# A change to a kernel

A Trainium2 kernel in raw Bass. Each change is traced through the code before it is run; then its result is given, and at the end why.

## The inputs

From the reference program:

~~~python
D_MODEL = 1024
BATCH = 1
SEQ = 1024
DEPTH = 1
DEC_BATCH = 1
DEC_SEQ = 32
PAST_LEN = 512
CHUNK = 64
D_LRU = 1024
N_LRU_BLOCKS = 8
LRU_BLOCK = D_LRU // N_LRU_BLOCKS
CONV_WIDTH = 4
LRU_C = 8.0
N_RET_HEADS = 8
RET_QK_DIM = 128
RET_V_DIM = 128
D_RET_QK = N_RET_HEADS * RET_QK_DIM
D_RET_V = N_RET_HEADS * RET_V_DIM
ROPE_BASE = 10000.0
N_GROUPS = 4
EXPERTS_PER_GROUP = 8
N_EXPERTS = N_GROUPS * EXPERTS_PER_GROUP
TOP_K = 2
D_EXPERT = 512
MOE_BLOCK = 128
EPS = 1e-6
IN_WIDTHS = (D_LRU, D_LRU, D_RET_QK, D_RET_QK, D_RET_V, D_RET_V, D_MODEL, D_MODEL)
D_IN = sum(IN_WIDTHS)
kernel_name = "hybrid_rglru_retention_hmoe_stream_step"
~~~

The reference program's inputs, by name, type and shape:

~~~text
x_prompt: float32 [1, 1024, 1024]
x_sample: float32 [1, 32, 1024]
cache_conv: float32 [1, 1, 3, 1024]
state_lru: float32 [1, 1, 1024]
state_ret: float32 [1, 1, 8, 128, 128]
norm_mix_g: float32 [1, 1024]
w_in: float32 [1, 1024, 8192]
conv_w: float32 [1, 4, 1024]
conv_b: float32 [1, 1024]
lru_wa: float32 [1, 8, 128, 128]
lru_ba: float32 [1, 1024]
lru_wx: float32 [1, 8, 128, 128]
lru_bx: float32 [1, 1024]
lru_lambda: float32 [1, 1024]
ret_gn_g: float32 [1, 1024]
w_lru_o: float32 [1, 1024, 1024]
w_ret_o: float32 [1, 1024, 1024]
w_out: float32 [1, 1024, 1024]
norm_ffn_g: float32 [1, 1024]
w_router_group: float32 [1, 1024, 4]
b_router_group: float32 [1, 4]
w_router_expert: float32 [1, 1024, 32]
b_router_expert: float32 [1, 32]
w_exp_gate: float32 [1, 32, 1024, 512]
w_exp_up: float32 [1, 32, 1024, 512]
w_exp_down: float32 [1, 32, 512, 1024]
norm_final_g: float32 [1024]
~~~

## The kernel

This version passes the check below. Parts that the changes do not touch are left out, as marked.

~~~python
from contextlib import ExitStack
import numpy as np
import concourse.bass as bass
from concourse import mybir
F32 = mybir.dt.float32
F32R = mybir.dt.float32r
U32 = mybir.dt.uint32
I32 = mybir.dt.int32
ALU = mybir.AluOpType
ACT = mybir.ActivationFunctionType
AX = mybir.AxisListType
ds = bass.ds
P = 128
D = 1024
KD = D // P
SEQ = 1024
DEC = 32
PAST = 512
T = SEQ + DEC
NT = SEQ // P
NTILE = NT + 1
CT = 3
CW = T // CT
# ... lines 24 to 29 left out
HEADS = 8
GROUPS = 4
PER_GROUP = 8
E = GROUPS * PER_GROUP
FE = 512
KF = FE // P
CHUNK_W = 4 * FE
SLOTS = 96
ROUT = GROUPS + E
# ... lines 39 to 45 left out
ST_N = 64
# ... lines 47 to 99 left out
class Steps:
    def __init__(self, eng, sem, base=0):
        self.eng, self.sem, self.base, self.n = eng, sem, base, 0
# ... lines 103 to 110 left out
class Mixer:
    def __init__(self, nc, ctx, R):
        self.nc, self.passed = nc, R.passed
        sb = lambda n, s, d=F32: ctx.enter_context(nc.sbuf_tensor(n, s, d))
        sem = lambda n: R.spend(ctx.enter_context(nc.semaphore(f"job_{n}")))
        self.xn_hi = sb("xn_hi", [P, KD, T], F32R)
        self.xn_lo = sb("xn_lo", [P, KD, T], F32R)
        self.u = R.u.rearrange("p (k t) -> p k t", k=KD)
        self.w_raw = [sb(f"w_raw{s}", [P, KD, P]) for s in range(2)]
        self.w_hi = [sb(f"w_hi{s}", [P, KD, P], F32R) for s in range(2)]
        self.w_lo = [sb(f"w_lo{s}", [P, KD, P], F32R) for s in range(2)]
        self.gate = [sb(f"gate{b}", [P, T]) for b in range(2)]
        self.spare = sb("spare", [P, T])
        self.psum = [self.bank_set(ctx, s) for s in range(2)]
        self.raw_in = [sem(f"raw_in{s}") for s in range(2)]
        self.hi_done = [sem(f"hi_done{s}") for s in range(2)]
        self.split_done = [sem(f"split_done{s}") for s in range(2)]
        self.tile_done = [sem(f"tile_done{s}") for s in range(2)]
        self.tile_free = [sem(f"tile_free{s}") for s in range(2)]
    def bank_set(self, ctx, s):
        return [ctx.enter_context(self.nc.psum_tensor(f"job_ps{s}{c}", [P, 512], F32)) for c in range(CT)]
class Jobs:
    def __init__(self, M, before):
        self.M, self.before = M, before
    def load(self, sp, s, turn, src):
        M, turn = self.M, turn + self.before
# ... lines 137 to 139 left out
    def split(self, pool, s, turn):
        M, turn = self.M, turn + self.before
        pool.wait_ge(M.raw_in[s], turn * 16 + 16)
        if not (isinstance(turn, int) and turn == 0):
            wait_alone(pool, M.tile_done[s], turn * CT, M.passed)
        pool.tensor_copy(M.w_hi[s][:], M.w_raw[s][:]).then_inc(M.hi_done[s], 1)
        pool.wait_ge(M.hi_done[s], turn + 1)
        pool.tensor_tensor(M.w_lo[s][:], M.w_raw[s][:], M.w_hi[s][:].bitcast(F32),
                           ALU.subtract).then_inc(M.split_done[s], 1)
    def column(self, pe, s, turn, c, x_hi, x_lo, before_k=lambda k: None):
        M, turn = self.M, turn + self.before
# ... lines 151 to 153 left out
        cols = slice(c * CW, (c + 1) * CW)
        out = M.psum[s][c][:, 0:CW]
        for k in range(KD):
# ... lines 157 to 159 left out
            mm = pe.matmul(out, M.w_lo[s][:, k, :], x_hi[:, k, cols], start=False, stop=(k == KD - 1))
        mm.then_inc(M.tile_done[s], 1)
    def product(self, pe, s, turn, x_hi, x_lo, after=lambda c: None):
# ... lines 163 to 165 left out
    def tile_ready(self, eng, s, turn, c):
        eng.wait_ge(self.M.tile_done[s], (turn + self.before) * CT + c + 1)
    def tile_taken(self, eng, s, turn, c):
        eng.wait_ge(self.M.tile_free[s], (turn + self.before) * CT + c + 1)
    def taken(self, eng, s, turn):
        eng.wait_ge(self.M.tile_free[s], (turn + self.before) * CT + CT)
class Programs:
    def __init__(self, sync, gpsimd, tensor, scalar, vector):
        self.sync, self.gpsimd, self.tensor, self.scalar, self.vector = sync, gpsimd, tensor, scalar, vector
def normalise(nc, keep, A, R, J, following):
    M = J.M
# ... lines 177 to 179 left out
    with ExitStack() as ctx:
        sb = lambda n, s, d=F32: ctx.enter_context(nc.sbuf_tensor(f"nm_{n}", s, d))
        sem = lambda n: R.spend(keep.enter_context(nc.semaphore(f"nm_{n}")))
# ... lines 183 to 185 left out
        ones = sb("ones", [P, 4 * P])
        warm = sb("warm", [P, 2])
        sp_e, sp_s, sp_q, sp_a = (sb(n, [P, 8]) for n in ("sp_e", "sp_s", "sp_q", "sp_a"))
        total = [ctx.enter_context(nc.psum_tensor(f"nm_total{b}", [P, 512], F32)) for b in range(2)]
# ... lines 190 to 197 left out
        cols = lambda c: slice(c * CW, (c + 1) * CW)
# ... lines 199 to 211 left out
    def tensor(pe):
        def sums(c):
            if c == 2:
                pe.wait_ge(rms_done, 1)
            for m, ks in enumerate(PARTS[c]):
                pe.wait_ge(sq_done, PARTS_BEFORE[c] + m + 1)
                for k in range(ks.start, ks.stop):
                    mm = pe.matmul(total[c % 2][:, 0:CW], ones[:, 0:P], sq[c % 2][:, k, :],
                                   start=(k == 0), stop=(k == KD - 1))
            mm.then_inc(summed, 1)
        def column(s, c):
# ... lines 223 to 229 left out
            for m, ks in enumerate(HALVES):
                pe.wait_ge(lo_done, 2 * c + m + 1)
                for k in range(ks.start, ks.stop):
                    mm = pe.matmul(out, M.w_hi[s][:, k, :], M.xn_lo[:, k, cols(c)], start=False, stop=(k == KD - 1))
# ... lines 234 to 245 left out
    def scalar(act):
# ... lines 247 to 266 left out
        def weights(s):
            act.wait_ge(M.raw_in[s], 16)
            act.activation(M.w_hi[s][:], M.w_raw[s][:], ACT.Copy).then_inc(M.hi_done[s], 1)
# ... lines 270 to 282 left out
    def vector(dve):
# ... lines 284 to 306 left out
        def weights(s):
            dve.wait_ge(M.hi_done[s], 1)
            dve.tensor_tensor(M.w_lo[s][:], M.w_raw[s][:], M.w_hi[s][:].bitcast(F32),
                              ALU.subtract).then_inc(M.split_done[s], 1)
# ... lines 311 to 328 left out
def lru(nc, keep, A, R, J, following):
    M = J.M
    with ExitStack() as ctx:
        sb = lambda n, s, d=F32: ctx.enter_context(nc.sbuf_tensor(n, s, d))
        sem = lambda n: R.spend(keep.enter_context(nc.semaphore(f"lru_{n}")))
        psum = M.psum
# ... lines 335 to 363 left out
        LATE = 2
# ... lines 365 to 384 left out
    def tensor(pe):
        def gates(n, c):
            if c == 0:
                pe.wait_ge(wg_in, n * 32 + 32)
                pe.wait_ge(xc_done, n + 1)
            for g in range(2):
                if n or c:
                    pe.wait_ge(gate_free[g], n * CT + c)
                pe.matmul(pg[g][:, 0:CG], wg[:, g, :], xc[:, c * CG:(c + 1) * CG],
                          start=True, stop=True).then_inc(gate_done, 1)
        for n in range(KD):
            if n:
                J.product(pe, 1, n, M.xn_hi, M.xn_lo, lambda c: gates(n - 1, 2) if n <= LATE and c == 0 else None)
            if n < LATE:
                J.product(pe, 0, n + 1, M.xn_hi, M.xn_lo, lambda c: gates(n, c - 1) if c else None)
            elif n < LAST:
                J.product(pe, 0, n + 1, M.xn_hi, M.xn_lo, lambda c: gates(n, c))
        for c in range(CT):
            gates(LAST, c)
        J.product(pe, 0, KD, M.xn_hi, M.xn_lo)
    def scalar(act):
# ... lines 406 to 424 left out
        def sigmoids(n):
            for c in range(CT):
                for g, (dst, bias) in enumerate(((r, PR_BA), (ig[n % 2], PR_BX))):
                    act.wait_ge(gate_done, n * (2 * CT) + 2 * c + g + 1)
                    act.activation(dst[:, c * CG:(c + 1) * CG], pg[g][:, 0:CG], ACT.Sigmoid,
                                   bias=R.par[:, n + bias:n + bias + 1]).then_inc(gate_free[g], 1)
# ... lines 431 to 448 left out
    def vector(dve):
        stage = R.stage[:].rearrange("p (j n) -> p j n", n=KD)
        def conv(n):
            st = Steps(dve, conv_step, n * CONV_STEPS)
            J.taken(dve, 0, n)
            if n:
                dve.wait_ge(gate_done, n * (2 * CT))
# ... lines 456 to 467 left out
        def mult(n):
# ... lines 469 to 472 left out
            dve.wait_ge(gate_free[1], n * CT + CT)
# ... lines 474 to 478 left out
        def scan(n):
# ... lines 480 to 492 left out
            dve.tensor_tensor(M.u[:, n, SEQ:T], gl[n % 2][:, SEQ:T], hs[:, S0:XC], ALU.mult).then_inc(u_done, 1)
# ... lines 494 to 508 left out
        if k == 0:
            dve.wait_ge(u_done, KD)
    p = Programs(sync, gpsimd, tensor, scalar, vector)
# ... lines 512 to 518 stand in the diff
        sem = lambda n: R.spend(keep.enter_context(nc.semaphore(f"{tag}_{n}")))
        psum = M.psum
        u_hi = sb("u_hi", [P, KD, T], F32R)
        u_lo = sb("u_lo", [P, KD, T], F32R)
        sg, old = M.gate, M.spare
        u_hi_done = sem("u_hi_done")
        u_split = sem("u_split")
        m_done = sem("m_done")
        m_step = sem("m_step")
        m_stored = [sem(f"m_stored{b}") for b in range(2)]
        old_in = sem("old_in")
        w_gate = A["w_in"][0][:, gate_col * D:(gate_col + 1) * D]
        w_out = A[w_out_name][0]
    def all_stored(eng):
        for b in range(2):
            eng.wait_ge(m_stored[b], 16 * KD // 2)
    gate_at = lambda j: (1, j - 1) if j else (0, 0)
    out_at = lambda j: (0, j + 1) if j < KD - 1 or following else (1, KD - 1)
    def sync(sp):
# ... lines 538 to 542 left out
        def load_out(j):
            J.load(sp, *out_at(j), w_out[:, j * P:(j + 1) * P])
# ... lines 545 to 550 left out
        if entry:
            entry(sp)
        load_old(0)
# ... lines 554 to 563 stand in the diff
                load_old(j + 1)
    def gpsimd(pool):
        for j in range(KD):
            J.split(pool, *out_at(j))
            if j + 2 < KD:
                J.split(pool, *gate_at(j + 2))
            elif following:
                J.split(pool, 1, j + 1)
    def tensor(pe):
        def split_of(k):
            pe.wait_ge(u_split, k + 1)
        for c in range(CT):
            J.column(pe, *gate_at(1), c, M.xn_hi, M.xn_lo, before_k=lambda k: pe_between(pe, c, k))
        for j in range(KD):
            J.column(pe, *out_at(j), 0, u_hi, u_lo, before_k=split_of if j == 0 else lambda k: None)
            for c in range(1, CT):
                J.column(pe, *out_at(j), c, u_hi, u_lo)
            if j + 2 < KD:
# ... lines 582 to 587 stand in the diff
                act.wait_ge(m_stored[j % 2], 16 * (j // 2))
            s, turn = gate_at(j)
            for c in range(CT):
                J.tile_ready(act, s, turn, c)
                act.activation(sg[j % 2][:, c * CW:(c + 1) * CW], psum[s][c][:, 0:CW],
                               ACT.Sigmoid).then_inc(M.tile_free[s], 1)
        sigmoid(0)
        before.after_first_gate(act)
        for k in range(KD):
            before.u_hi_free(act, k)
# ... lines 598 to 603 stand in the diff
            dve.wait_ge(u_hi_done, k + 1)
            dve.tensor_tensor(u_lo[:, k, :], M.u[:, k, :], u_hi[:, k, :].bitcast(F32),
                              ALU.subtract).then_inc(u_split, 1)
    def vector(dve):
        u_lo_part(dve, before.late_k)
        for j in range(KD):
            m = sg[j % 2]
            s, turn = out_at(j)
            for c in range(CT):
                cols = slice(c * CW, (c + 1) * CW)
                J.tile_taken(dve, *gate_at(j), c if gate_at(j)[0] != s else CT - 1)
                J.tile_ready(dve, s, turn, c)
                dve.tensor_tensor(m[:, cols], psum[s][c][:, 0:CW], m[:, cols], ALU.mult).then_inc(M.tile_free[s], 1)
                J.tile_taken(dve, s, turn, c)
                if src is None:
                    dve.sem_inc(m_done, 1)
                    continue
# ... lines 621 to 630 stand in the diff
    FIRST = ORDER[5:8] + ORDER[9:14:2] + ORDER[14:]
    LAST = ORDER[0:5] + ORDER[8:13:2]
    def __init__(self, nc, ctx, keep, R):
        self.passed = R.passed
        self.bank = [ctx.enter_context(nc.psum_tensor(f"ret_turn{b}", [P, 4, P], F32)) for b in range(2)]
        self.free = [R.spend(keep.enter_context(nc.semaphore(f"ret_turn_free{b}"))) for b in range(2)]
        self.done = {s: R.spend(keep.enter_context(nc.semaphore(f"ret_{s}_done"))) for s in ("sc", "o", "vt", "ot", "kt", "kv")}
    def at(self, kind, h, stage, c):
        in_loop, bank_of = ({place: i % 2 for i, place in enumerate(some)}
                            for some in (self.ORDER, self.LAST if kind == "last" else self.ORDER))
        places = {"first": self.FIRST, "loop": self.ORDER, "last": self.LAST}
# ... lines 642 to 644 left out
        before = sum(bank_of[p] == bank for p in mine[:mine.index((stage, c))])
        if kind != "first":
            before += used(self.FIRST)
            before = (h - 1) * used(self.ORDER) + before
        return bank, before
    def claim(self, pe, kind, h, stage, c):
        b, before = self.at(kind, h, stage, c)
        if not (isinstance(before, int) and before == 0):
            wait_alone(pe, self.free[b], before, self.passed)
# ... lines 654 to 658 left out
    def taken(self, eng, kind, h, stage, c):
        b, before = self.at(kind, h, stage, c)
        wait_alone(eng, self.free[b], before + 1, self.passed)
def tiles_of(c):
    return range(4 * c, 4 * c + 4) if c < 2 else [NT]
def retention(nc, keep, A, R, J, out_prompt, out_sample, following, earlier):
    M = J.M
    with ExitStack() as ctx:
        sb = lambda n, s, d=F32: ctx.enter_context(nc.sbuf_tensor(f"ret_{n}", s, d))
        sem = lambda n: R.spend(keep.enter_context(nc.semaphore(f"ret_{n}")))
        psum = M.psum
# ... lines 670 to 703 left out
        cols = lambda t: slice(t * P, (t + 1) * P) if t < NT else slice(SEQ, T)
        rows = lambda t: P if t < NT else DEC
# ... lines 706 to 835 left out
    def last_turned(pe, c, k):
# ... lines 837 to 840 left out
    def deviation(act, head):
        act.wait_ge(centred, (head + 1) * NTILE)
        act.activation(sd[:], mv[:, :, 1:2].rearrange("p t o -> p (t o)"), ACT.Sqrt,
                       bias=R.eps[:]).then_inc(sd_out, 1)
    def scalar(act):
        def take(s, turn, dst, func, after=lambda c: None):
# ... lines 847 to 850 left out
        def step_of(kind, h):
# ... lines 852 to 858 left out
            def earlier(stage, steps=3):
# ... lines 860 to 918 left out
        def gated(kind, step, head, before=lambda c: None):
# ... lines 920 to 1001 left out
    def u_hi_free(act, k):
        if k == 0:
            act.wait_ge(turns.done["o"], HEADS * 3)
        if k == KD - 1:
            act.wait_ge(u_done, HEADS * 3)
    def u_lo_free(dve, k):
        if k == 0:
            dve.wait_ge(stored, 32 * HEADS)
    def spare_free(sp):
        earlier.all_stored(sp)
        sp.wait_ge(u_done, HEADS * 3)
    def all_stored(sp):
        sp.wait_ge(stored, 32 * HEADS)
    p = Programs(sync, gpsimd, tensor, scalar, vector)
    p.after_first_gate, p.u_hi_free, p.u_lo_free = after_first_gate, u_hi_free, u_lo_free
    p.last_turned, p.spare_free, p.all_stored, p.late_k = last_turned, spare_free, all_stored, range(5, KD)
    return p
EARLY, LATE = slice(0, 6), slice(6, NTILE)
class Router:
    def __init__(self, nc, ctx, R, H):
        sb = lambda n, s, d=F32: ctx.enter_context(nc.sbuf_tensor(f"rt_{n}", s, d))
        sem = lambda n: ctx.enter_context(nc.semaphore(f"rt_{n}"))
# ... lines 1024 to 1042 left out
        took = sb("took", [P, NTILE, E])
        before = sb("before", [P, NTILE + 1, E])
        tmp = picked[:].rearrange("p t g j -> p t (g j)")
        rank = [sb(f"rank{k}", [P, NTILE]) for k in range(2)]
# ... lines 1047 to 1057 stand in the diff
        pst = bank[0:ST_N, (NTILE + 3) * E:(NTILE + 3) * E + P]
        step = sem("step")
        g_in = sem("g_in")
        d_in = sem("d_in")
# ... lines 1062 to 1080 left out
        def choose(dve, ts):
# ... lines 1082 to 1092 left out
            dve.tensor_tensor(g_exp[:, ts], g, wide(g_max, GROUPS, ts), ALU.subtract).then_inc(g_in, 1)
# ... lines 1094 to 1119 left out
            dve.tensor_tensor(ratio[:, ts], v[1][:, ts], v[0][:, ts], ALU.subtract).then_inc(d_in, 1)
# ... lines 1121 to 1136 left out
        def vector(dve):
            choose(dve, LATE)
            place(dve, LATE)
            weigh_gates(dve, st)
            dve.wait_ge(slots_turned, 1)
            st.did(dve.tensor_scalar(slot_none[:], self.pm, 0.5, NOWHERE, ALU.is_lt, ALU.mult))
            st.link(dve.tensor_copy(slot_f[:], self.pm))
            st.link(dve.scalar_tensor_tensor(out=slot_f[:], in0=slot_f[:], scalar=-1.0, in1=slot_none[:],
                                             op0=ALU.add, op1=ALU.add))
            for k in range(2):
                dve.tensor_copy(H.row[k][:], slot_f[:, Chunks.ID[k]:Chunks.ID[k] + 1]).then_inc(self.first_rows, 1)
            dve.tensor_copy(H.slots[:], slot_f[:]).then_inc(self.slots_done, 1)
            self.steps = st
# ... lines 1150 to 1181 left out
        def sample_rows(dve, last_two):
# ... lines 1183 to 1186 left out
            for k, e in enumerate(last_two):
                dve.tensor_copy(self.sample_row[k][:], slot_none[:, e:e + 1]).then_inc(self.sample_rows_done, 1)
            st.link(dve.memset(slot_none[:, 0:1], NOWHERE))
            dve.tensor_copy(self.no_row[:], slot_none[:, 0:1]).then_inc(self.sample_rows_done, 1)
        self.sample_rows = sample_rows
        def stage_out(act):
            act.wait_ge(st_turned, 1)
            act.activation(H.small[:], pst, ACT.Copy).then_inc(self.st_out, 1)
        self.stage_out = stage_out
        def scalar(act):
            act.wait_ge(g_in, 2)
            act.activation(g_exp[:], g_exp[:], ACT.Exp).then_inc(exp_out, 1)
            act.wait_ge(d_in, 2)
            act.activation(ratio[:], ratio[:], ACT.Exp).then_inc(exp_out, 1)
        def scalar_weights(act):
            act.wait_ge(w_turned, 1)
            act.activation(H.w_slot[:], pw, ACT.Copy).then_inc(self.weights_out, 1)
            act.wait_ge(self.weights_out, 1)
        def tensor_weights(pe):
            for k in range(2):
                pe.wait_ge(hw_done, k + 1)
                for t in range(NTILE):
                    n = P if t < NT else DEC
                    mm = pe.matmul(pw, in_slot[k][0:n, t, :].bitcast(F32), self.hw[k][0:n, t, :],
                                   start=(k == 0 and t == 0), stop=(k == 1 and t == NT))
            mm.then_inc(w_turned, 1)
# ... lines 1213 to 1219 left out
        def slots_of(pe, ts, k):
            for t in range(ts.start, ts.stop):
                n = P if t < NT else DEC
                mm = pe.matmul(self.pm, in_slot[k][0:n, t, :], ids[k][0:n, t, :],
# ... lines 1224 to 1228 left out
        def tensor(pe):
            pe.wait_ge(in_slot_done, 2)
            pe.transpose(pst, R.stage[:], R.ident[:]).then_inc(st_turned, 1)
            pe.wait_ge(self.st_out, 1)
            for k in range(2):
                slots_of(pe, EARLY, k)
            unused_products(pe, 5)
            pe.wait_ge(took_done, 2)
            n = LATE.start * E
            pe.matmul(pr[:, n:], R.const[:, CN_ONE:CN_ONE + P],
                      before[:, LATE.start:NTILE + 1].rearrange("p t e -> p (t e)"), start=True, stop=False)
            pe.matmul(pr[:, n:NTILE * E], R.const[:, CN_TRI:CN_TRI + P], took[:, LATE].rearrange("p t e -> p (t e)"),
                      start=False, stop=True).then_inc(rank_done, 1)
            for k in range(2):
                pe.wait_ge(in_slot_done, 3 + k)
                mm = slots_of(pe, LATE, k)
            mm.then_inc(slots_turned, 1)
            unused_products(pe, 5)
        self.vector, self.scalar, self.tensor = vector, scalar, tensor
        self.choose_early = lambda dve: choose(dve, EARLY)
        self.place_early = lambda dve: place(dve, EARLY)
# ... lines 1250 to 1267 stand in the diff
        w_rt = sb("w_router", [P, KD, ROUT])
        ss, rms, rstd = (sb(n, [P, NTILE]) for n in ("sum_sq", "rms", "rstd"))
        g_ffn = sb("g_ffn", [P, D])
# ... lines 1271 to 1282 stand in the diff
        rstd_done = sem("rstd_done")
        xf_done, gained = sem("xf_done"), sem("gained")
        turned = sem("turned")
# ... lines 1286 to 1289 left out
        N2 = D // 512
        rows = lambda t: P if t < NT else DEC
        span = lambda t: slice(t * P, t * P + rows(t))
    def sync(sp):
        m_view = merged.rearrange("k p t -> p k t")
        def load_m(t):
            b, n = t % 2, rows(t)
            if t >= 2:
                sp.wait_ge(m_lo_done, t - 1)
            sp.dma_start(m_raw[b][:, :, 0:n], m_view[:, :, span(t)]).then_inc(m_in[b], 16)
        def load_x(t):
            b, n = t % XR, rows(t)
            if t >= XR:
                sp.wait_ge(h_stored[b], 16 * (t // XR))
                sp.wait_ge(xf_done, t - XR + 1)
# ... lines 1305 to 1314 stand in the diff
        for t in range(2, NTILE):
            load_m(t)
            if t >= XR:
                load_x(t)
            if t == 2:
                sp.wait_ge(w_lo_done, KD)
            if t - 2 < Chunks.FIRST:
                load_chunk(sp, A, H, *Chunks.ORDER[t - 2], t - 2)
        for c in range(NTILE - 2, Chunks.FIRST):
            load_chunk(sp, A, H, *Chunks.ORDER[c], c)
    def gpsimd(pool):
        pool.dma_start(g_ffn[:], A["norm_ffn_g"][0].partition_broadcast(P)).then_inc(rt_in, 16)
        for name, at, n in (("w_router_group", 0, GROUPS), ("w_router_expert", GROUPS, E)):
            pool.dma_start(w_rt[:, :, at:at + n], A[name][0].rearrange("(k p) n -> p k n", p=P)).then_inc(rt_in, 16)
        pool.dma_start(H.bias[:, 0:GROUPS], A["b_router_group"][0].partition_broadcast(P)).then_inc(rt_in, 16)
        pool.dma_start(H.bias[:, GROUPS:ROUT], A["b_router_expert"][0].partition_broadcast(P)).then_inc(rt_in, 16)
        pool.wait_ge(rt_in, 80)
        g_col = R.par[:, PR_GFFN:PR_GFFN + KD]
        pool.tensor_tensor(w_rt[:], w_rt[:], g_col.unsqueeze(2).broadcast_to((P, KD, ROUT)),
                           ALU.mult).then_inc(rt_scaled, 1)
        for t in range(NTILE):
            n = rows(t)
            pool.wait_ge(h_done[1], t + 1)
            pool.dma_start(h_rows[span(t), :], hx[t % XR][0:n, :]).then_inc(h_stored[t % XR], 16)
            pool.wait_ge(xf_done, t + 1)
            pool.dma_start(xf_rows[span(t), :], xf[t % 2][0:n, :]).then_inc(xf_stored[t % 2], 16)
    def tensor(pe):
        def project(t, half, between=lambda: None):
            b, n = t % 2, rows(t)
            pe.wait_ge(m_lo_done, t + 1)
            if t:
                pe.wait_ge(h_done[half], t)
# ... lines 1347 to 1354 stand in the diff
                pe.matmul(out, m_hi[b][:, k, 0:n], w_lo[:, k, at], start=False, stop=False)
                mm = pe.matmul(out, m_lo[b][:, k, 0:n], w_hi[:, k, at], start=False, stop=(k == KD - 1))
            mm.then_inc(out_done[half], 1)
        def turn(t):
            n = rows(t)
# ... lines 1360 to 1366 left out
                    ins.then_inc(turned, 1)
        def logits(t):
            n = rows(t)
# ... lines 1370 to 1383 stand in the diff
                project(t, 1)
            if t == NT:
                project(t, 1, lambda: logits(NT - 1))
            elif t:
                logits(t - 1)
            if t == EARLY.stop + 1:
                router.rank_early(pe)
    def scalar(act):
        def split(t):
            b, n = t % 2, rows(t)
            act.wait_ge(m_in[b], 16 * (t // 2) + 16)
            if t >= 2:
                act.wait_ge(out_done[1], t - 1)
            act.activation(m_hi[b][:, :, 0:n], m_raw[b][:, :, 0:n], ACT.Copy).then_inc(m_hi_done, 1)
        def norm(t):
# ... lines 1399 to 1408 left out
            act.activation(rms[0:n, t:t + 1], ss[0:n, t:t + 1], ACT.Sqrt, bias=R.eps[0:n, :],
                           scale=1.0 / D).then_inc(rms_done, 1)
            if t == NT:
                act.wait_ge(rstd_done, t + 1)
                act.wait_ge(gained, 2)
                act.activation(xf[b][0:n, :], xf[b][0:n, :], ACT.Copy, scale=rstd[0:n, t:t + 1]).then_inc(xf_done, 1)
                return
            if t + 2 < NTILE:
                split(t + 2)
            act.wait_ge(logit_done, t)
            for m in range(2):
                act.wait_ge(turned, t * 2 + m + 1)
                act.activation(h_t[:, 4 * m:4 * m + 4, 0:n], pt[m][:, :, 0:n], ACT.Copy).then_inc(h_t_done, 1)
# ... lines 1422 to 1436 stand in the diff
        def split(t):
            b, n = t % 2, rows(t)
            dve.wait_ge(m_hi_done, t + 1)
            dve.tensor_tensor(m_lo[b][:, :, 0:n], m_raw[b][:, :, 0:n], m_hi[b][:, :, 0:n].bitcast(F32),
                              ALU.subtract).then_inc(m_lo_done, 1)
        def norm(t):
            b, n = t % XR, rows(t)
            dve.wait_ge(x_in[b], 16 * (t // XR) + 16)
            for half in range(N2):
                at = slice(half * 512, half * 512 + 512)
                dve.wait_ge(out_done[half], t + 1)
# ... lines 1448 to 1465 left out
            if t == NT:
                dve.wait_ge(logit_done, t + 1)
                dve.wait_ge(logit_out, t)
# ... lines 1469 to 1490 stand in the diff
                dve.wait_ge(logit_out, EARLY.stop)
                router.choose_early(dve)
            if t == EARLY.stop + 1:
                router.place_early(dve)
    p = Programs(sync, gpsimd, tensor, scalar, vector)
    p.projected = lambda eng: eng.wait_ge(out_done[1], NTILE)
    p.logits_out = lambda eng: eng.wait_ge(logit_out, NTILE)
    return p
class Chunks:
    FIRST = 8
    RAW = 15
    SPLIT = 3
    ORDER = [(e, c) for s in range(E + 1)
# ... lines 1504 to 1506 left out
def load_chunk(sp, A, H, e, c, n):
    b = n % Chunks.RAW
    sp.dma_start(H.raw[b][0], A["w_chunks"][Chunks.ID[e], c]).then_inc(H.raw_in[b], 16)
def experts(nc, keep, A, R, H, router, earlier, xf_rows, h_rows, outs):
    with ExitStack() as ctx:
        sb = lambda n, s, d=F32: ctx.enter_context(nc.sbuf_tensor(f"ex_{n}", s, d))
        sem = lambda n: keep.enter_context(nc.semaphore(f"ex_{n}"))
# ... lines 1514 to 1524 stand in the diff
        h_hi, h_lo = sb("h_hi", [P, KF, SLOTS], F32R), sb("h_lo", [P, KF, SLOTS], F32R)
        y = [sb(f"y_rows{b}", [P, D]) for b in range(2)]
        pg, pu, ph = ps("gate", [P, FE]), ps("up", [P, FE]), ps("h_turned", [P, KF, P])
        px = [ps(f"x_turned{m}", [P, 4, P]) for m in range(2)]
        py = [ps(f"y{m}", [P, 512]) for m in range(2)]
        slot_ident = R.ident[0:SLOTS, 0:SLOTS]
        hi_done, lo_done, used = sem("hi_done"), sem("lo_done"), sem("used")
        xe_in = [sem(f"xe_in{b}") for b in range(XE)]
# ... lines 1533 to 1542 left out
        router.unused = py[0][:]
        router.late(ctx, py[1], g_fin[0:1, :].rearrange("p (a b) -> p a b", a=E))
        osem = lambda n: keep.enter_context(nc.semaphore(f"ov_{n}"))
# ... lines 1546 to 1558 left out
        fsem = lambda n: keep.enter_context(nc.semaphore(f"fi_{n}"))
# ... lines 1560 to 1569 left out
        al_stored = fsem("all_stored")
        h_in = [fsem(f"h_in{t}") for t in range(NTILE)]
        g_in, st_stored, out_stored = fsem("g_in"), fsem("st_stored"), fsem("out_stored")
        sq_done, rms_done, rstd_done, out_done = fsem("sq_done"), fsem("rms_done"), fsem("rstd_done"), fsem("out_done")
# ... lines 1574 to 1577 left out
        ROOTS = tiles[0:5] + [("rows", 0)] + tiles[5:] + [("rows", 1)]
        SCALED = tiles[0:7] + [("rows", 0)] + tiles[7:] + [("rows", 1)]
        out_rows = lambda t: y_prompt[0, span(t), :] if t < NT else y_sample[0]
        def over_experts(eng, each, ahead=lambda: None, behind=lambda: None):
            eng.wait_ge(router.over_set, 1)
# ... lines 1583 to 1899 left out
        def root(x, n, at, squared, rooted, i, to=junk):
# ... lines 1901 to 2035 left out
def view_twice(nc, ctx, name, width):
    with ExitStack() as plain:
        x = plain.enter_context(nc.sbuf_tensor(name, [P, width], F32))
    return x[:], ctx.enter_context(nc.sbuf_tensor(f"{name}_lo", [P, width], F32R))[:]
class Resident:
    def __init__(self, nc, ctx):
        sb = lambda n, s, d=F32: ctx.enter_context(nc.sbuf_tensor(n, s, d))
        self.passed = ctx.enter_context(nc.semaphore("passed"))
        self.cleared = ctx.enter_context(nc.semaphore("cleared"))
        self.spent = []
        self.const = sb("const", [P, CN_N])
        self.ident = self.const[:, CN_ID:CN_ID + P]
        self.par = sb("par", [P, PR_N])
# ... lines 2049 to 2055 stand in the diff
        self.spent.append(sem)
        return sem
class Routed:
# ... lines 2059 to 2064 stand in the diff
        self.raw_in = [ctx.enter_context(nc.semaphore(f"raw_in{c}")) for c in range(Chunks.RAW)]
        self.XR = 3
        self.h_stored = [ctx.enter_context(nc.semaphore(f"h_stored{b}")) for b in range(self.XR)]
        self.xf_stored = [ctx.enter_context(nc.semaphore(f"xf_stored{b}")) for b in range(2)]
# ... lines 2069 to 2079 stand in the diff
    y_prompt, y_sample, conv_p, lru_p, ret_p, conv_s, lru_s, ret_s = outs
    merged_lru = nc.dram_tensor("merged_lru", (KD, P, T), F32).ap()
    merged = nc.dram_tensor("merged", (KD, P, T), F32).ap()
    h_rows = nc.dram_tensor("h_rows", (T, D), F32).ap()
# ... lines 2084 to 2089 stand in the diff
            nm = normalise(nc, mixer, A, R, Jobs(M, 0), (block("w_in", 0), block("w_in", 1)))
            ru = lru(nc, mixer, A, R, Jobs(M, 0), (block("w_in", 6), A["w_in"][0][:, 6 * D + P:6 * D + 2 * P]))
            ml = merge(nc, mixer, A, R, Jobs(M, KD), "ml", 6, "w_lru_o", None, merged_lru,
# ... lines 2093 to 2100 stand in the diff
                @program.sync
                def _(sp):
# ... lines 2103 to 2109 stand in the diff
                        stage.gpsimd(pool)
                @program.tensor
                def _(pe):
# ... lines 2113 to 2118 left out
                @program.vector
                def _(dve):
                    for stage in stages:
# ... lines 2122 to 2128 stand in the diff
            def _(sp):
                op.sync(sp)
                ex.sync(sp)
# ... lines 2132 to 2153 left out
def kernel(**inputs):
# ... lines 2155 to 2158 left out
    arrays, A = {}, {}
    tables, small = shape_tables()
# ... lines 2161 to 2166 left out
    for name, a in [(n, inputs[n]) for n in _INS] + [("w_chunks", chunks), ("par_columns", par), ("x_columns", columns),
# ... lines 2168 to 2170 left out
        A[name] = nc.dram_tensor(f"in_{name}", a.shape, mybir.dt.from_np(a.dtype), kind="ExternalInput").ap()
# ... lines 2172 to 2175 left out
~~~

## The check

Each version is built for the chip and then run in the instruction-level simulator with its race detector on. The run must end, and the outputs must be finite and agree with the reference within bounds. A version can fail by a data race, a semaphore race, a deadlock, NaN or inf, wrong values, a read of memory that it has not written, or a refusal by the build. The simulator fills memory that was never written with NaN and refuses most reads of bytes that still belong to an earlier tile.

## Change 1, to the kernel above

~~~diff
--- before.py
+++ after.py
@@ -512,7 +512,7 @@
     p.u_hi_free, p.u_lo_free, p.late_k, p.after_first_gate = u_hi_free, u_lo_free, range(KD), lambda act: None
     return p
 def merge(nc, keep, A, R, J, tag, gate_col, w_out_name, src, dst, following, before, pe_between=lambda pe, c, k: None,
-          entry=None):
+          entry=None, then=None):
     M = J.M
     with ExitStack() as ctx:
         sb = lambda n, s, d=F32: ctx.enter_context(nc.sbuf_tensor(f"{tag}_{n}", s, d))
@@ -554,10 +554,11 @@
         for j in range(KD):
             load_gate(j + 3) if j + 3 <= KD + 1 else None
             load_out(j + 2) if j + 2 < KD else None
-            if j == KD - 2 and not following:
+            if then and j == 3:
                 sp.wait_ge(u_split, KD)
-                for k in range(KD):
-                    sp.dma_start(R.u[:, k * D:(k + 1) * D], A["w_out"][0][k * P:(k + 1) * P, :]).then_inc(R.w_out_in, 16)
+                then.load_w(sp)
+            if then and j == KD - 2:
+                then.load_m(sp, m_stored)
             sp.wait_ge(m_done, j * CT + CT)
             sp.dma_start(dst[j], sg[j % 2][:]).then_inc(m_stored[j % 2], 16)
             if j + 1 < KD:
@@ -582,6 +583,8 @@
                 J.product(pe, *gate_at(j + 2), M.xn_hi, M.xn_lo)
             elif following and j + 2 == KD:
                 J.product(pe, 1, KD - 1, M.xn_hi, M.xn_lo)
+        if then:
+            then.tensor(pe)
     def scalar(act):
         def sigmoid(j):
             if j >= 2:
@@ -598,6 +601,8 @@
             act.activation(u_hi[:, k, :], M.u[:, k, :], ACT.Copy).then_inc(u_hi_done, 1)
         for j in range(1, KD):
             sigmoid(j)
+        if then:
+            then.scalar(act, m_done, sg)
     def u_lo_part(dve, ks):
         for k in ks:
             before.u_lo_free(dve, k)
@@ -621,10 +626,85 @@
                 if c == 0:
                     dve.wait_ge(old_in, j * 16 + 16)
                 dve.tensor_tensor(m[:, cols], m[:, cols], old[:, cols], ALU.add).then_inc(m_done, 1)
+                if then:
+                    then.vector(dve, j, c, m_done, sg)
     p = Programs(sync, gpsimd, tensor, scalar, vector)
     p.u_lo_part, p.all_stored = u_lo_part, all_stored
     p.last_product = lambda eng: J.tile_ready(eng, *out_at(KD - 1), CT - 1)
     return p
+class OutEarly:
+    READY = 2
+    LOADED = KD - 2
+    def __init__(self, nc, keep, A, R, J, B, merged):
+        self.A, self.R, self.J, self.B, self.merged = A, R, J, B, merged
+        self.part = R.spend(keep.enter_context(nc.semaphore("oe_part")))
+    def load_w(self, sp):
+        for k in range(KD):
+            sp.dma_start(self.B.w_raw[k], self.A["w_out"][0][k * P:(k + 1) * P, :]).then_inc(self.R.w_out_in, 16)
+    def load_m(self, sp, m_stored):
+        M, n = self.J.M, self.LOADED
+        for b in range(2):
+            sp.wait_ge(m_stored[b], 16 * n // 2)
+        for t in range(self.READY):
+            sp.wait_ge(M.split_done[t], self.J.before + KD)
+            sp.dma_start(self.B.m_raw[t][:, 0:n, :],
+                         self.merged.rearrange("k p t -> p k t")[:, 0:n, t * P:t * P + P]).then_inc(self.R.m_in[t], 16)
+    def scalar(self, act, m_done, sg):
+        R, B, J, n = self.R, self.B, self.J, self.LOADED
+        J.tile_ready(act, 1, KD - 2, CT - 1)
+        act.wait_ge(R.w_out_in, 16 * KD)
+        for k in range(KD):
+            act.activation(B.w_hi[:, k, :], B.w_raw[k], ACT.Copy).then_inc(R.w_hi_done, 1)
+        for t in range(self.READY):
+            cols = slice(t * P, t * P + P)
+            J.tile_ready(act, t, KD - 1, CT - 1)
+            act.wait_ge(R.m_in[t], 16)
+            act.activation(B.m_hi[t][:, 0:n, :], B.m_raw[t][:, 0:n, :], ACT.Copy).then_inc(self.part, 1)
+            act.wait_ge(m_done, n * CT + 1)
+            act.activation(B.m_hi[t][:, n, :], sg[0][:, cols], ACT.Copy).then_inc(self.part, 1)
+            act.wait_ge(m_done, (n + 1) * CT + 1)
+            act.activation(B.m_hi[t][:, n + 1, :], sg[1][:, cols], ACT.Copy).then_inc(R.m_hi_done, 1)
+    def vector(self, dve, j, c, m_done, sg):
+        R, B, n = self.R, self.B, self.LOADED
+        if j == KD - 2:
+            for k in range(3 * c, min(3 * c + 3, KD)):
+                dve.wait_ge(R.w_hi_done, k + 1)
+                dve.tensor_tensor(B.w_lo[:, k, :], B.w_raw[k], B.w_hi[:, k, :].bitcast(F32),
+                                  ALU.subtract).then_inc(R.w_lo_done, 1)
+        if j == KD - 1 and c:
+            t = c - 1
+            cols = slice(t * P, t * P + P)
+            dve.wait_ge(self.part, 2 * t + 2)
+            dve.tensor_tensor(B.m_lo[t][:, 0:n, :], B.m_raw[t][:, 0:n, :], B.m_hi[t][:, 0:n, :].bitcast(F32), ALU.subtract)
+            dve.wait_ge(m_done, (n + 1) * CT + 1)
+            dve.tensor_tensor(B.m_lo[t][:, n, :], sg[0][:, cols], B.m_hi[t][:, n, :].bitcast(F32), ALU.subtract)
+            dve.wait_ge(R.m_hi_done, t + 1)
+            dve.tensor_tensor(B.m_lo[t][:, n + 1, :], sg[1][:, cols], B.m_hi[t][:, n + 1, :].bitcast(F32),
+                              ALU.subtract).then_inc(R.m_lo_done, 1)
+    def tensor(self, pe):
+        R, B, J = self.R, self.B, self.J
+        J.taken(pe, 0, KD - 1)
+        pe.wait_ge(R.m_lo_done, 1)
+        out = J.M.psum[0][1][:]
+        for k in range(KD):
+            pe.wait_ge(R.w_lo_done, k + 1)
+            pe.matmul(out, B.m_hi[0][:, k, :], B.w_hi[:, k, 0:512], start=(k == 0), stop=False)
+            pe.matmul(out, B.m_hi[0][:, k, :], B.w_lo[:, k, 0:512], start=False, stop=False)
+            mm = pe.matmul(out, B.m_lo[0][:, k, :], B.w_hi[:, k, 0:512], start=False, stop=(k == KD - 1))
+        mm.then_inc(R.out_done, 1)
+class OutBuffers:
+    def __init__(self, nc, R):
+        with ExitStack() as plain:
+            sb = lambda n, s, d=F32: plain.enter_context(nc.sbuf_tensor(f"op_{n}", s, d))
+            over = T * KD - D * KD
+            self.w_raw = [R.u[:, k * D:(k + 1) * D] for k in range(KD)]
+            self.w_hi = sb("w_hi", [P, KD, D], F32R)
+            sb("over_hi", [P, over])
+            self.w_lo = sb("w_lo", [P, KD, D], F32R)
+            sb("over_lo", [P, over])
+            self.m_raw = [sb(f"m_raw{b}", [P, KD, P]) for b in range(2)]
+            self.m_hi = [sb(f"m_hi{b}", [P, KD, P], F32R) for b in range(2)]
+            self.m_lo = [sb(f"m_lo{b}", [P, KD, P], F32R) for b in range(2)]
 class Turns:
     ORDER = (("sc", 1), ("sc", 2), ("o", 0), ("o", 1), ("o", 2), ("vt", 0), ("vt", 1), ("vt", 2), ("ot", 0), ("kt", 0),
              ("ot", 1), ("kt", 1), ("ot", 2), ("kt", 2), ("kv", 0), ("kv", 1), ("kv", 2), ("sc", 0))
@@ -1047,11 +1127,7 @@
         fits = [sb(f"fits{k}", [P, NTILE]) for k in range(2)]
         in_slot = [sb(f"in_slot{k}", [P, NTILE, SLOTS], F32R) for k in range(2)]
         ids = [sb(f"ids{k}", [P, NTILE, E], F32R) for k in range(2)]
-        slot_f, slot_none = sb("slot_f", [SLOTS, E]), sb("slot_none", [SLOTS, E])
-        over = sb("over", [1, E])
-        over_n = sb("over_n", [1, E])
-        ones = sb("ones", [1, E])
-        over_f = sb("over_f", [1, E + 1])
+        slot_f, slot_none, over, over_n, ones, over_f = H.slot_f, H.slot_none, H.full, H.full_n, H.ones, H.over_f
         bank = ctx.enter_context(nc.psum_tensor("rt_bank", [P, 512], F32))
         pr = bank[:, 0:(NTILE + 1) * E]
         pw = bank[0:SLOTS, (NTILE + 2) * E:(NTILE + 3) * E]
@@ -1250,18 +1326,13 @@
         self.rank_early, self.late = rank_early, late
         self.scalar_weights, self.tensor_weights = scalar_weights, tensor_weights
         self.weigh_slots, self.weigh_over_rows, self.weigh_over = weigh_slots, weigh_over_rows, weigh_over
-def out_proj(nc, keep, A, R, H, router, merged, xf_rows, h_rows):
+def out_proj(nc, keep, A, R, H, B, router, earlier, merged, xf_rows, h_rows):
     with ExitStack() as ctx:
         sb = lambda n, s, d=F32: ctx.enter_context(nc.sbuf_tensor(f"op_{n}", s, d))
         sem = lambda n: keep.enter_context(nc.semaphore(f"op_{n}"))
         ps = lambda n, s: ctx.enter_context(nc.psum_tensor(f"op_{n}", s, F32))
         XR = H.XR
-        w_raw = [R.u[:, k * D:(k + 1) * D] for k in range(KD)]
-        w_hi = sb("w_hi", [P, KD, D], F32R)
-        w_lo = sb("w_lo", [P, KD, D], F32R)
-        m_raw = [sb(f"m_raw{b}", [P, KD, P]) for b in range(2)]
-        m_hi = [sb(f"m_hi{b}", [P, KD, P], F32R) for b in range(2)]
-        m_lo = [sb(f"m_lo{b}", [P, KD, P], F32R) for b in range(2)]
+        w_hi, w_lo, m_raw, m_hi, m_lo = B.w_hi, B.w_lo, B.m_raw, B.m_hi, B.m_lo
         hx = [sb(f"h_tile{b}", [P, D]) for b in range(XR)]
         h_t = sb("h_turned", [P, KD, P])
         xf = [sb(f"xf{b}", [P, D]) for b in range(2)]
@@ -1271,12 +1342,10 @@
         po = [ps(f"out{n}", [P, 512]) for n in range(2)]
         pt = [ps(f"turned{n}", [P, 4, P]) for n in range(2)]
         pl = ps("logits", [P, ROUT])
-        w_hi_done, w_lo_done = sem("w_hi_done"), sem("w_lo_done")
-        m_in = [sem(f"m_in{b}") for b in range(2)]
-        m_hi_done, m_lo_done = sem("m_hi_done"), sem("m_lo_done")
+        w_lo_done, m_in, m_hi_done, m_lo_done = R.w_lo_done, R.m_in, R.m_hi_done, R.m_lo_done
         x_in = [sem(f"x_in{b}") for b in range(XR)]
         rt_in, rt_scaled = sem("rt_in"), sem("rt_scaled")
-        out_done = [sem(f"out_done{n}") for n in range(2)]
+        out_done = [R.out_done, sem("out_done1")]
         h_done = [sem(f"h_done{n}") for n in range(2)]
         h_stored, xf_stored = H.h_stored, H.xf_stored
         sq_done, rms_done = sem("sq_done"), sem("rms_done")
@@ -1305,10 +1374,9 @@
                 sp.wait_ge(turned, 2 * (t - XR + 1))
             src = A["x_prompt"][0, span(t), :] if t < NT else A["x_sample"][0]
             sp.dma_start(hx[b][0:n, :], src).then_inc(x_in[b], 16)
-        load_m(0)
-        load_m(1)
         for t in range(XR):
             load_x(t)
+        earlier.all_stored(sp)
         for s in R.spent:
             sp.sem_clear(s)
         sp.sem_inc(R.cleared, 1)
@@ -1347,8 +1415,6 @@
             out = po[half][0:n, :]
             at = slice(half * 512, half * 512 + 512)
             for k in range(KD):
-                if t == 0:
-                    pe.wait_ge(w_lo_done, k + 1)
                 if k == KD // 2:
                     between()
                 pe.matmul(out, m_hi[b][:, k, 0:n], w_hi[:, k, at], start=(k == 0), stop=False)
@@ -1370,14 +1436,14 @@
             pe.wait_ge(h_t_done, t * 2 + 2)
             if t:
                 pe.wait_ge(logit_out, t)
+            else:
+                pe.wait_ge(rt_scaled, 1)
             for k in range(KD):
                 mm = pe.matmul(pl[0:n, :], h_t[:, k, 0:n], w_rt[:, k, :], start=(k == 0), stop=(k == KD - 1))
             mm.then_inc(logit_done, 1)
         for t in range(NTILE + 1):
-            if t < NTILE:
+            if 0 < t < NTILE:
                 project(t, 0)
-            if t == 1:
-                pe.wait_ge(rt_scaled, 1)
             if t:
                 turn(t - 1)
             if t < NT:
@@ -1422,15 +1488,7 @@
             act.wait_ge(logit_done, t + 1)
             act.wait_ge(rstd_done, t + 1)
             act.activation(H.logits[0:n, t, :], pl[0:n, :], ACT.Copy, scale=rstd[0:n, t:t + 1]).then_inc(logit_out, 1)
-        def weights(ks):
-            act.wait_ge(R.w_out_in, 16 * KD)
-            for k in ks:
-                act.activation(w_hi[:, k, :], w_raw[k], ACT.Copy).then_inc(w_hi_done, 1)
         act.wait_ge(init, 1)
-        weights(range(0, 3))
-        split(0)
-        weights(range(3, KD))
-        split(1)
         for t in range(NTILE):
             norm(t)
     def vector(dve):
@@ -1469,22 +1527,14 @@
                 dve.tensor_scalar(H.logits[0:n, t, :], pl[0:n, :], rstd[0:n, t:t + 1], None,
                                   ALU.mult).then_inc(logit_out, 1)
                 return
+            if t == 0:
+                dve.wait_ge(rt_in, 80)
             dve.scalar_tensor_tensor(out=xf[t % 2][0:n, :], in0=hx[b][0:n, :],
                                      scalar=rstd[0:n, t:t + 1], in1=g_ffn[0:n, :],
                                      op0=ALU.mult, op1=ALU.mult).then_inc(xf_done, 1)
             if t + 2 < NTILE:
                 split(t + 2)
-        def weights(ks):
-            for k in ks:
-                dve.wait_ge(w_hi_done, k + 1)
-                dve.tensor_tensor(w_lo[:, k, :], w_raw[k], w_hi[:, k, :].bitcast(F32),
-                                  ALU.subtract).then_inc(w_lo_done, 1)
         dve.memset(H.logits[:], 0.0).then_inc(init, 1)
-        weights(range(0, 3))
-        split(0)
-        weights(range(3, KD))
-        dve.wait_ge(rt_in, 80)
-        split(1)
         for t in range(NTILE):
             norm(t)
             if t == EARLY.stop:
@@ -1514,11 +1564,11 @@
         ps = lambda n, s: ctx.enter_context(nc.psum_tensor(f"ex_{n}", s, F32))
         SPLIT, RAW, AT, N_CHUNKS = Chunks.SPLIT, Chunks.RAW, Chunks.AT, len(Chunks.ORDER)
         y_prompt, y_sample, conv_p, lru_p, conv_s, lru_s = outs
-        w_hi = [sb(f"w_hi{c}", [P, CHUNK_W], F32R) for c in range(SPLIT)]
-        H.raw += [view_twice(nc, ctx, f"ex_raw{c}", CHUNK_W) for c in range(Chunks.FIRST, RAW)]
+        w_hi = H.w_hi
+        H.raw += H.later
         raw, w_lo = [x for x, _ in H.raw], [x for _, x in H.raw]
         XE, ROWS = 2, Routed.ROWS
-        xe = [sb(f"rows{b}", [P, D]) for b in range(XE)]
+        xe = H.xe
         row = H.row
         x_hi, x_lo = sb("x_hi", [P, KD, SLOTS], F32R), sb("x_lo", [P, KD, SLOTS], F32R)
         sil, hid = sb("silu", [P, FE]), sb("hidden", [P, FE])
@@ -2049,7 +2099,12 @@
         self.stage = sb("stage", [P, ST_N])
         self.eps = sb("eps", [P, 1])
         self.u, self.u_lo = view_twice(nc, ctx, "u", KD * T)
-        self.w_out_in = ctx.enter_context(nc.semaphore("w_out_in"))
+        sem = lambda n: ctx.enter_context(nc.semaphore(n))
+        self.w_out_in = sem("w_out_in")
+        self.w_hi_done, self.w_lo_done = sem("w_out_hi_done"), sem("w_out_lo_done")
+        self.m_in = [sem(f"m_in{b}") for b in range(2)]
+        self.m_hi_done, self.m_lo_done = sem("m_hi_done"), sem("m_lo_done")
+        self.out_done = sem("out_done")
         self.lam_neg = sb("lam_neg", [P, 8])
         self.lam_pos = sb("lam_pos", [P, 8])
     def spend(self, sem):
@@ -2059,6 +2114,23 @@
     ROWS = 4
     def __init__(self, nc, ctx, R):
         sb = lambda n, s, d=F32: ctx.enter_context(nc.sbuf_tensor(f"h_{n}", s, d))
+        twice = lambda c: view_twice(nc, ctx, f"ex_raw{c}", CHUNK_W)
+        self.later = [twice(c) for c in range(Chunks.FIRST, Chunks.FIRST + 4)]
+        self.small = sb("small", [ST_N, P])
+        self.slots = sb("slots", [SLOTS, E], U32)
+        self.w_slot = sb("w_slot", [SLOTS, E])
+        self.row = [sb(f"row{b}", [SLOTS, 1], U32) for b in range(self.ROWS)]
+        sb("pad_hi", [P, P // 4])
+        self.later += [twice(c) for c in range(Chunks.FIRST + 4, Chunks.RAW)]
+        self.w_hi = [sb("chunk_hi0", [P, CHUNK_W], F32R)]
+        self.bias = sb("bias", [P, ROUT])
+        self.slot_f, self.slot_none = sb("slot_f", [SLOTS, E]), sb("slot_none", [SLOTS, E])
+        self.full, self.full_n = sb("full", [1, E]), sb("full_n", [1, E])
+        self.ones = sb("ones", [1, E])
+        self.over_f = sb("over_f", [1, E + 1])
+        sb("pad_lo", [P, P // 8])
+        self.w_hi += [sb(f"chunk_hi{c}", [P, CHUNK_W], F32R) for c in range(1, Chunks.SPLIT)]
+        self.xe = [sb(f"rows{b}", [P, D]) for b in range(2)]
         self.more, more_lo = view_twice(nc, ctx, "raw_more", 4 * CHUNK_W)
         self.raw = [tuple(x[:, c * CHUNK_W:(c + 1) * CHUNK_W] for x in pair)
                     for pair in ((R.u, R.u_lo), (self.more, more_lo)) for c in range(4)]
@@ -2069,11 +2141,6 @@
         self.h_stores = lambda b: len(range(b, NTILE, self.XR))
         self.xf_stores = lambda b: len(range(b, NTILE, 2))
         self.logits = sb("logits", [P, NTILE, ROUT])
-        self.bias = sb("bias", [P, ROUT])
-        self.slots = sb("slots", [SLOTS, E], U32)
-        self.w_slot = sb("w_slot", [SLOTS, E])
-        self.row = [sb(f"row{b}", [SLOTS, 1], U32) for b in range(self.ROWS)]
-        self.small = sb("small", [ST_N, P])
         self.w_over = sb("w_over", [P, NTILE, E])
         self.over = sb("over", [1, E + 1], I32)
 def trunk_kernel(nc, A, outs):
@@ -2084,6 +2151,7 @@
     xf_rows = nc.dram_tensor("xf_rows", (T, D), F32).ap()
     with ExitStack() as ctx:
         R = Resident(nc, ctx)
+        B = OutBuffers(nc, R)
         with ExitStack() as mixer:
             M = Mixer(nc, mixer, R)
             block = lambda name, col=0: A[name][0][:, col * D:col * D + P]
@@ -2093,8 +2161,9 @@
                        (block("w_in", 4), block("w_in", 3)), ru)
             rt = retention(nc, mixer, A, R, Jobs(M, 2 * KD), ret_p[0, 0], ret_s[0, 0],
                            (block("w_in", 7), A["w_in"][0][:, 7 * D + P:7 * D + 2 * P]), ml)
-            mr = merge(nc, mixer, A, R, Jobs(M, 2 * KD + 2 * HEADS), "mr", 7, "w_ret_o", merged_lru, merged, None, rt,
-                       rt.last_turned, rt.spare_free)
+            last = Jobs(M, 2 * KD + 2 * HEADS)
+            mr = merge(nc, mixer, A, R, last, "mr", 7, "w_ret_o", merged_lru, merged, None, rt, rt.last_turned,
+                       rt.spare_free, OutEarly(nc, mixer, A, R, last, B, merged))
             rt.next_split = mr.u_lo_part
             stages = (nm, ru, ml, rt, mr)
             with nc.Block() as program:
@@ -2103,7 +2172,6 @@
                     for stage in stages:
                         stage.sync(sp)
                     rt.all_stored(sp)
-                    mr.all_stored(sp)
                 @program.gpsimd
                 def _(pool):
                     for stage in stages:
@@ -2122,7 +2190,7 @@
                         stage.vector(dve)
         H = Routed(nc, ctx, R)
         router = Router(nc, ctx, R, H)
-        op = out_proj(nc, ctx, A, R, H, router, merged, xf_rows, h_rows)
+        op = out_proj(nc, ctx, A, R, H, B, router, mr, merged, xf_rows, h_rows)
         ex = experts(nc, ctx, A, R, H, router, op, xf_rows, h_rows, (y_prompt, y_sample, conv_p, lru_p, conv_s, lru_s))
         with nc.Block() as program:
             @program.sync
~~~

### Trace

1. The hunks in order.
- `merge` gains `then`; the `w_out` load into `R.u` moves from j = 6 to j = 3; `then.load_m` runs at j = 6; hooks on PE, ACT and DVE.
- `OutEarly`: semaphore `oe_part`; splits of `w_out` and of m tiles 0 and 1; one product into `M.psum[0][1]`.
- `OutBuffers`: `op_w_hi`, `op_w_lo`, `op_m_raw/hi/lo`, allocated and released at once, so they lie over the Mixer's bytes.
- `Router` takes `slot_f`, `slot_none`, `over`, `over_n`, `ones`, `over_f` from `H`.
- `out_proj`: buffers from `B`, semaphores from `R`; `load_m(0/1)`, `weights`, `split(0/1)`, `project(0, 0)` removed; `all_stored`, `rt_scaled`, `rt_in` waits moved.
- `experts`, `Resident`, `Routed`: buffers move into `H` with pads; new resident semaphores.
- `trunk_kernel`: `B` is built before `Mixer`; `mr.all_stored(sp)` leaves the first block.

2. What lies under what? `w_hi` has 8192 floats and `over` 8·1056 − 8·1024 = 256, together 8448 = `xn_hi`. So `B.w_hi` lies on `xn_hi` and `B.w_lo` on `xn_lo`. `M.u` allocates nothing. Then `m_raw[b]`, `m_hi[b]`, `m_lo[b]` lie on `w_raw[b]`, `w_hi[b]`, `w_lo[b]`, 4 KiB each, with the same dtypes.

3. The jobs of `mr` (`following` is None, `before` = 16 + 16 = 32). `gate_at`: 0 → (0,0), j → (1, j−1). `out_at`: j < 7 → (0, j+1), 7 → (1,7). Each set runs turns 0..7. The last reader of `xn` is gate 7 = (1,6); the last jobs are (0,7) and (1,7).

4. Does `load_w` at j = 3 overwrite `R.u` too early? `sp.wait_ge(u_split, KD)` precedes it, and each `u_split` increment follows `u_hi_done`, so both readers of `M.u` are done. PE reads `u_hi`/`u_lo`, not `M.u`. `u_lo_part` comes before the DVE loop and needs no later load, so SP is not caught in a cycle.

5. `load_m` at j = 6. `m_stored[b] ≥ 16·6//2 = 48`: stores j = 0..5 are issued, three per semaphore, and store 6 is issued later, so 48 is exact. `split_done[t] ≥ 40` means turn 39 is split, so `w_raw[t]` has no reader left. `load_out(7)` was issued at j = 5; Pool's split of (1,7) needs `tile_done[1] ≥ 117`, which is gate 7. PE issues gate 7 after out 5, and neither needs SP past j = 6.

6. ACT hook. `tile_ready(act, 1, 6, 2)` is `tile_done[1] ≥ 38·3+3 = 117`: all `xn` reads are finished before `B.w_hi` is written. `w_out_in ≥ 128` covers eight DMAs. `tile_ready(act, t, 7, 2)` is `tile_done[t] ≥ 120`: the last product on `M.w_hi[t]` is finished before `B.m_hi[t]` is written. `m_done ≥ 19` is the add of j = 6, c = 0 on `sg[0]`, and `≥ 22` that of j = 7, c = 0 on `sg[1]`. Columns 0:256 lie inside CW = 352.

7. DVE hook at j = 6: c = 0, 1, 2 give k = 0..2, 3..5, 6..7, each behind `w_hi_done ≥ k+1`, which carries the `xn_lo` ordering of step 6. A cycle? ACT reaches the weights after `sigmoid(7)`, which needs `m_stored[1] ≥ 48` (store j = 5) and gate 7; neither needs DVE's j = 6. ACT's wait for `tile_done[0] ≥ 120` (out 6) comes after the weights. Out 7 needs `tile_free[1]` from `sigmoid(7)`, already issued.

8. DVE hook at j = 7. c = 1, t = 0: `part ≥ 2` covers both ACT writes of `m_hi[0][:, 0:7]`, and through them the last PE read of `M.w_lo[0]`. c = 2, t = 1: `part ≥ 4`; ACT needs `tile_done[1] ≥ 120` and `m_done ≥ 22`, both reachable. The three subtracts write disjoint slices. Only the third increments `m_lo_done`; the Trainium skill (PSUM — Partial Sum Buffer) states that the VectorE queue is strict FIFO and that an attached increment fires on completion. `sg[0]` was written by the add counted at 19, covered by `m_done ≥ 22`. The concurrent stores of `sg` only read it.

9. The early product. `J.taken(pe, 0, 7)` is `tile_free[0] ≥ 120`, so the DVE read of `psum[0][1]` is over. The output is 512 fp32 columns, one bank, opened by `start=(k == 0)`. `w_lo_done ≥ k+1` and `m_lo_done ≥ 1` cover all operands. DVE meanwhile reads `psum[1][c]`, other banks.

10. Who reads that product? `project(0, 0)` is removed, and DVE `norm(0)` waits `out_done[0] ≥ 1`, met by `R.out_done`. Its read of the PSUM half stands in left-out lines; the printed writer of tile t, half 0 is `po[0]`, and nothing writes `po[0]` under that name for t = 0. By allocation order: `job_ps00` is the first PSUM tensor, `job_ps01` the second. After the mixer's release, `rt_bank` comes first and `op_out0` second, so the addresses coincide if `Routed` and the left-out `Router` lines allocate no PSUM. The values are then in place, but the bytes were last written as `job_ps01`. The check refuses most reads of bytes that still belong to an earlier tile, and this read as `op_out0` fits that description. The SBUF buffers avoid it, since `B.*` are written and read under one handle.

11. Does anything overwrite `B` in the second block? Offsets from the base: `w_hi` 0..32768, `over_hi` to 33792, `w_lo` to 66560, `over_lo` to 67584, m buffers to 92160. In `Routed`: four chunks of 8192 B fill 0..32768; `small` 512, `slots` 128, `w_slot` 128, four rows, `pad_hi` 128 give 896 plus the rows, 1024 if each row takes 32 B. Three chunks plus `chunk_hi0` fill 32768 B. `bias` 144, five tensors of 128, `over_f` 132, `pad_lo` 64 give 980, 1024 at 32 B rounding. Two `chunk_hi` (16384) plus two `rows` (8192) fill 24576. With smaller rounding the small tensors still start in the gaps. The expert writes to these aliases stand in left-out lines.

12. Second-block counts. `m_in[b]` starts at 16; `load_m(2)` gives 32 = 16·1+16. `m_hi_done` and `m_lo_done` start at 2; `split(2)` waits 3. `load_m(2)` waits `m_lo_done ≥ 1`; `project(0, 1)` waits 1, and `w_lo_done` reached 8 before DVE's `m_lo_done` increments. `out_done[0]` = 1, then `project(1, 0)` gives 2. These semaphores are not in `R.spent`.

13. Moved `all_stored`: `m_stored[b] ≥ 64` precedes the clears and `load_m(2)`. But three `load_x` DMAs, Pool's loads and the DVE memset of `H.logits` now run without it, while stores 6 and 7 may still read `sg` at 92160..100608. `H.more` starts at 92160 and spans 32768 B; its loads come after the wait. `sg` is therefore not overwritten early. `oe_part` is cleared with its waits in the previous block. `rt_scaled` now guards `logits(0)` and `rt_in ≥ 80` guards the first `g_ffn` read.

14. Weighing. Steps 4 to 9 and 11 to 13 close on waits and counts. The open point is step 10: the first half of tile 0 is written as `job_ps01` and consumed as `op_out0`, with no write under the new name. That holds on every schedule, at the first DVE `norm(0)`. If ownership were not enforced there and the banks coincide, the run would give right values. The forecast is a refused read of another tile's bytes.

Verdict before the run: it reads memory that it has not written, or goes out of bounds (chance of passing: 36 in 100).

### Result

The version read memory that it had not written, or went out of bounds.

~~~text
RuntimeError: Attempt to read data for psum tensor op_out0 (id: 14) accessed memory that's potentially conflicting with
  - job_ps01 (line 131, 
~~~

## Trying a fix

Step 10 found this: `OutEarly.tensor` writes `J.M.psum[0][1]`, the `job_ps01` of the message, and tile 0's first half is read as `op_out0`. The message is cut after line 131. Writer and reader need one handle on that bank, as the `B` buffers have.

~~~diff
--- before.py
+++ after.py
@@ -686,5 +686,5 @@
         J.taken(pe, 0, KD - 1)
         pe.wait_ge(R.m_lo_done, 1)
-        out = J.M.psum[0][1][:]
+        out = B.out[:]
         for k in range(KD):
             pe.wait_ge(R.w_lo_done, k + 1)
@@ -706,4 +706,6 @@
             self.m_hi = [sb(f"m_hi{b}", [P, KD, P], F32R) for b in range(2)]
             self.m_lo = [sb(f"m_lo{b}", [P, KD, P], F32R) for b in range(2)]
+            plain.enter_context(nc.psum_tensor("op_early_pad", [P, 512], F32))
+            self.out = plain.enter_context(nc.psum_tensor("op_early_out", [P, 512], F32))
 class Turns:
     ORDER = (("sc", 1), ("sc", 2), ("o", 0), ("o", 1), ("o", 2), ("vt", 0), ("vt", 1), ("vt", 2), ("ot", 0), ("kt", 0),
@@ -1341,4 +1343,5 @@
         g_ffn = sb("g_ffn", [P, D])
         po = [ps(f"out{n}", [P, 512]) for n in range(2)]
+        po[0] = B.out
         pt = [ps(f"turned{n}", [P, 4, P]) for n in range(2)]
         pl = ps("logits", [P, ROUT])
~~~

`B.out` is the second bank allocated, so it lies on `job_ps01`, whose last reader `J.taken(pe, 0, KD - 1)` covers. The message places `op_out0` there too, and its allocation stays as the reservation. Product and read now share a handle. The risks are a left-out line that disturbs the bank order, and a later fault hidden behind the first: the expert buffers over `B`, or a wait moved in the second block. The first risk is small, the second moderate. Chance of passing: 80 in 100.

The patched version passed the check.

The run confirms that the refusal over tile 0's first half is gone and that no later fault showed in the check; the patched version was not run on a chip. The bank is likely the same, so the matmuls, waits and bytes stay as they were and only ownership changes: the patch quiets the check. It adds no order and gives up no overlap and no part of the change. The `op_out0` allocation only reserves the bank. That `op_early_out` lies on it rests on allocation order, which no run tested alone, and the reading line is left out.

## Why change 1 failed

The rule is the check's: most reads of bytes that still belong to an earlier tile are refused, whatever values they hold, and this one was. The kernel before the change was protected by `project(0, 0)`, which wrote `po[0]` before its reader. Likely only the checker objects: both tensors are full `[P, 512]` fp32 banks, the read is semaphore-ordered, and the Trainium skill (PSUM — Partial Sum Buffer) states that PSUM data persists. Not run on a chip.

The trace in hindsight. Step 10 decided it. It rested on left-out lines for the reader and on allocation order for the address; the message confirms the overlap and that ownership is enforced across the two names.

Step 8 holds: ACT passes the wait for `m_done ≥ 22` at t = 0, so the fourth `part` increment does stand behind it. Step 11 guessed the 32 B rounding and left the expert writes to unprinted lines; those aliases are untouched by the patched version, and its run raised nothing there. Its sentence "With smaller rounding the small tensors still start in the gaps" is false: at 4 B per row the first group takes 912 B, not 1024, so `bias` would start at 66448, inside `w_lo` (33792..66560). No second fault showed.

To carry over. When a producer moves into an earlier phase and writes through that phase's tensor, in PSUM or SBUF, check that the later reader uses the same tensor handle, or that its own tensor is written first. A coinciding address read under a new name, with no write under that name before it, is in most cases refused as a read of an earlier tile's bytes.
